# A change to a kernel

A Trainium2 kernel in Tile. Each change is traced through the code before it is run; then its result is given, and at the end why.

## The inputs

From the reference program:

~~~python
D_MODEL = 2048
BATCH = 1
SEQ = 256
DEPTH = 2
HEAD_DIM = 128
N_HEADS_DIFF = 4
DIFF_QK_DIM = 64
DIFF_V_DIM = 2 * DIFF_QK_DIM
DIFF_LAMBDA_STD = 0.1
N_HEADS_FOX = 6
FOX_HEAD_DIM = HEAD_DIM
FORGET_BIAS_MIN = 1.0
FORGET_BIAS_MAX = 4.0
N_HEADS_MLA = 6
MLA_Q_RANK = 512
MLA_KV_RANK = 256
MLA_NOPE_DIM = 128
MLA_ROPE_DIM = 64
MLA_QK_DIM = MLA_ROPE_DIM + MLA_NOPE_DIM
MLA_V_DIM = 128
MIX_WIDTH = N_HEADS_DIFF * DIFF_V_DIM + N_HEADS_FOX * FOX_HEAD_DIM + N_HEADS_MLA * MLA_V_DIM
D_FF = 4 * D_MODEL
ROPE_THETA = 500000.0
PARTIAL_ROT_DIM = DIFF_QK_DIM // 4
BLOCK_Q = 128
EPS = 1e-6
DIFF_Q_COLS = N_HEADS_DIFF * 2 * DIFF_QK_DIM
DIFF_V_COLS = N_HEADS_DIFF * DIFF_V_DIM
FOX_COLS = N_HEADS_FOX * FOX_HEAD_DIM
MLA_KV_DOWN_COLS = MLA_KV_RANK + MLA_ROPE_DIM
IN_SECTIONS = (DIFF_Q_COLS, DIFF_Q_COLS, DIFF_V_COLS,
               FOX_COLS, FOX_COLS, FOX_COLS, N_HEADS_FOX,
               MLA_Q_RANK, MLA_KV_DOWN_COLS)
_drawn_inputs = setup_inputs
def setup_inputs(seed: int = 0) -> dict:
    key = jax.random.key(seed)
    ks = jax.random.split(key, 24)
    def normal(k, shape, scale):
        return scale * jax.random.normal(k, shape, jnp.float32)
    def gain(k, dim):
        return 1.0 + normal(k, (DEPTH, dim), 0.05)
    L = DEPTH
    return {
        "x": normal(ks[0], (BATCH, SEQ, D_MODEL), 1.0),
        "norm_mix": gain(ks[1], D_MODEL),
        "w_in": normal(ks[2], (L, D_MODEL, IN_COLS), D_MODEL ** -0.5),
        "diff_q_norm": gain(ks[3], DIFF_QK_DIM),
        "diff_k_norm": gain(ks[4], DIFF_QK_DIM),
        "diff_lambda_q1": normal(ks[5], (L, DIFF_QK_DIM), DIFF_LAMBDA_STD),
        "diff_lambda_k1": normal(ks[6], (L, DIFF_QK_DIM), DIFF_LAMBDA_STD),
        "diff_lambda_q2": normal(ks[7], (L, DIFF_QK_DIM), DIFF_LAMBDA_STD),
        "diff_lambda_k2": normal(ks[8], (L, DIFF_QK_DIM), DIFF_LAMBDA_STD),
        "diff_subln": gain(ks[9], DIFF_V_DIM),
        "fox_q_norm": gain(ks[10], FOX_HEAD_DIM),
        "fox_k_norm": gain(ks[11], FOX_HEAD_DIM),
        "fox_forget_bias": jax.random.uniform(ks[12], (L, N_HEADS_FOX), jnp.float32,
                                              FORGET_BIAS_MIN, FORGET_BIAS_MAX),
        "mla_q_a_norm": gain(ks[13], MLA_Q_RANK),
        "mla_kv_a_norm": gain(ks[14], MLA_KV_RANK),
        "mla_w_q_up": normal(ks[15], (L, MLA_Q_RANK, N_HEADS_MLA * MLA_QK_DIM), MLA_Q_RANK ** -0.5),
        "mla_w_kv_up": normal(ks[16], (L, MLA_KV_RANK, N_HEADS_MLA * (MLA_NOPE_DIM + MLA_V_DIM)),
                              MLA_KV_RANK ** -0.5),
        "mla_q_norm": gain(ks[17], MLA_QK_DIM),
        "mla_k_norm": gain(ks[18], MLA_QK_DIM),
        "w_out": normal(ks[19], (L, MIX_WIDTH, D_MODEL), MIX_WIDTH ** -0.5),
        "norm_ffn": gain(ks[20], D_MODEL),
        "w_ff_up": normal(ks[21], (L, D_MODEL, D_FF), D_MODEL ** -0.5),
        "w_ff_down": normal(ks[22], (L, D_FF, D_MODEL), D_FF ** -0.5),
    }
def setup_inputs(seed=0):
    import zlib
    import numpy as np
    out = dict(_drawn_inputs(seed))
    spreads = {}
    factors = {'diff_k_norm': 2.669,
     'fox_q_norm': 5.121,
     'fox_k_norm': 5.241,
     'mla_q_a_norm': 8.0,
     'mla_kv_a_norm': 5.268,
     'mla_q_norm': 8.0,
     'mla_k_norm': 8.0}
    for name, (base, spread) in spreads.items():
        noise = np.random.default_rng([zlib.crc32(name.encode()), seed]).standard_normal(out[name].shape)
        drawn = base * np.exp(spread * noise) if base else spread * noise
        out[name] = __import__('jax').numpy.asarray(drawn.astype(out[name].dtype))
    for name, factor in factors.items():
        out[name] = (out[name] * factor).astype(out[name].dtype)
    return out
~~~

## The kernel

This version passes the check below. Parts that the changes do not touch are left out, as marked.

~~~python
import math
from collections import deque
from contextlib import ExitStack
import numpy as np
import concourse.bass as bass
import concourse.tile as tile
from concourse import mybir
from concourse._compat import with_exitstack
F32 = mybir.dt.float32
F32R = mybir.dt.float32r
BF16 = mybir.dt.bfloat16
I32 = mybir.dt.int32
AF = mybir.ActivationFunctionType
ALU = mybir.AluOpType
AX = mybir.AxisListType
P = 128
D_MODEL = 2048
SEQ = 256
DEPTH = 2
NK = D_MODEL // P
NT = SEQ // P
# ... lines 22 to 45 left out
WIDTH = {g: sum(b - a for a, b in cols) for g, cols in GROUPS.items()}
HEAD_ORDER = [10, 11, 12, 13, 14, 15, 4, 5, 6, 7, 8, 9, 0, 1, 2, 3]
PP = {}
_n = 0
for _name, _w in (("mix", 16), ("ffn", 16), ("qa", 4), ("kva", 2), ("fq", 1), ("fk", 1),
                  ("subln", 1), ("mqn", 1), ("mkn", 1)):
    PP[_name] = slice(_n, _n + _w)
    _n += _w
N_PP = _n
BC = {}
_n = 0
for _name, _w in (("dq", 64), ("dk", 64), ("mq", 64), ("mk", 64), ("fb", 6),
                  ("lq1", 64), ("lq2", 64), ("lk1", 64), ("lk2", 64)):
    BC[_name] = slice(_n, _n + _w)
    _n += _w
N_BC = _n
# ... lines 62 to 68 stand in the diff
        self.tasks = deque()
        self.rate = 1.25
        self.due = 0.0
    def add(self, *stages):
        self.tasks.extend(stages)
    def one(self):
        while self.tasks:
            try:
                return next(self.tasks[0])
            except StopIteration:
                self.tasks.popleft()
    def step(self):
        self.due = min(self.due + self.rate, 4.0)
        while self.due >= 1.0:
            self.due -= 1.0
            self.one()
    def finish(self):
        while self.tasks:
            self.one()
def side_by_side(stages, width=2):
    rest, active = deque(stages), []
    while rest or active:
        while rest and len(active) < width:
            active.append(rest.popleft())
        for a in list(active):
            try:
                next(a)
                yield
# ... lines 97 to 99 left out
def trunk_kernel(ctx: ExitStack, tc: tile.TileContext, ins: dict, out: bass.AP):
    nc = tc.nc
    cp = ctx.enter_context(tc.tile_pool(name="cp", bufs=1))
    wp = ctx.enter_context(tc.tile_pool(name="wp", bufs=3))
    hp = ctx.enter_context(tc.tile_pool(name="hp", bufs=8))
    ap = ctx.enter_context(tc.tile_pool(name="ap", bufs=2))
    sp = ctx.enter_context(tc.tile_pool(name="sp", bufs=2))
    ps_acc = ctx.enter_context(tc.tile_pool(name="ps_acc", bufs=4, space=bass.MemoryType.PSUM))
    ps_t = ctx.enter_context(tc.tile_pool(name="ps_t", bufs=4, space=bass.MemoryType.PSUM))
    def acc_tile(name):
# ... lines 110 to 117 stand in the diff
    def load_pp(l):
        pp[l] = sp.tile([P, N_PP], F32, tag="pp", name=f"pp{l}")
        nc.sync.dma_start(pp[l], ins["pp"][l])
    def load_bc(l):
        bc[l] = sp.tile([P, N_BC], F32, tag="bc", name=f"bc{l}", bufs=1)
        nc.sync.dma_start(bc[l], ins["bc"][l:l + 1, :].to_broadcast([P, N_BC]))
    zeros = cp.tile([P, 512], BF16, name="zeros")
    nc.vector.memset(zeros, 0.0)
    warm = t_tile("warm")
    for _ in range(WARM):
        mm(warm, zeros[:, :P], zeros, True, True)
# ... lines 129 to 135 stand in the diff
    ones_upto = cst[:, P:3 * P]
    pick = cst[:, 5 * P:]
    lfx = cp.tile([P, NT, P], F32, name="lfx")
    nc.gpsimd.memset(lfx, 0.0)
    half = []
    for j in range(4):
        h = cp.tile([P, SEQ], F32, name=f"half{j}")
        nc.gpsimd.memset(h, 0.0)
        half.append(h)
    def load_w(src, n, pieces=1):
        raw = wp.tile([P, 1024], F32, tag="wraw", name="wraw", bufs=5)
        hi = wp.tile([P, 1024], F32R, tag="whi", name="whi", bufs=3)
        lo = wp.tile([P, 1024], F32R, tag="wlo", name="wlo", bufs=3)
        for i in range(pieces):
            cols = slice(i * n // pieces, (i + 1) * n // pieces)
            nc.sync.dma_start(raw[:, cols], src[:, cols])
            nc.scalar.activation(hi[:, cols], raw[:, cols], AF.Copy)
            nc.vector.tensor_tensor(lo[:, cols], raw[:, cols], hi[:, cols], ALU.subtract)
        return hi, lo
    def parts_tile(tag, name):
        return hp.tile([P, 2, 2, SEQ], F32R, tag=tag, name=name)
    def split_to(dst, src, gain):
        if gain is None:
            nc.scalar.activation(dst[:, 0, :], src, AF.Copy)
            nc.vector.tensor_tensor(dst[:, 1, :], src, dst[:, 0, :], ALU.subtract)
        else:
            nc.scalar.activation(dst[:, 0, :], src, AF.Copy, scale=gain)
            nc.vector.scalar_tensor_tensor(dst[:, 1, :], src, gain, dst[:, 0, :], ALU.mult, ALU.subtract)
    def rsqrt_of(ss, n, spans, name):
        a = sp.tile([P, 48], F32, tag="rs_a", name=f"a_{name}")
        y = sp.tile([P, 48], F32, tag="rs_y", name=f"y_{name}", bufs=3)
        w = sp.tile([P, 48], F32, tag="rs_w", name=f"w_{name}")
        for sl, d in spans:
            nc.vector.tensor_scalar(a[:, sl], ss[:, sl], 1.0 / d, EPS, ALU.mult, ALU.add)
        nc.vector.tensor_scalar(y[:, :n].bitcast(I32), a[:, :n].bitcast(I32), -0.5, RSQRT_SEED, ALU.mult, ALU.add)
        for _ in range(3):
            nc.vector.tensor_tensor(w[:, :n], y[:, :n], y[:, :n], ALU.mult)
# ... lines 173 to 194 stand in the diff
                for i in range(2):
# ... lines 196 to 201 stand in the diff
            for i, (c, j) in enumerate(chunks):
                wk = w[:, off + i * P:off + (i + 1) * P]
                if w is hi:
# ... lines 205 to 213 stand in the diff
        k = 0
        for src, kk in loads:
            while k and any(j >= len(h_) for h_, j, _ in chunks[k:k + kk]):
# ... lines 217 to 228 stand in the diff
    def w_in_group(l, g, h, evacuate, then=lambda: None):
        n = WIDTH[g]
        loads = [(ins[f"w_{g}"][l, i], 2) for i in range(NK // 2)]
        acc = product([(h, k // 2, k % 2) for k in range(NK)], loads, n, g, pieces=2 if g == "mq" and l == 0 else 1)
        then()
# ... lines 234 to 240 stand in the diff
        for q_cols, k_cols, out in ((slice(0, P), slice(0, P), s[:, :P]), (slice(P, SEQ), slice(0, SEQ), s[:, P:3 * P])):
            for i, (q, k) in enumerate(zip(q_terms, k_terms)):
                mm(out, q[:, q_cols], k[:, k_cols], i == 0, i == n - 1 and decay is None)
            if decay is not None:
                mm(out, decay[0][:, q_cols], decay[1][:, k_cols], False, True)
        return s
    def exps(s):
        nm = sp.tile([P, 2], F32, tag="nm", name="nm", bufs=4)
        p = ap.tile([P, 3 * P], F32, tag="p", name="p", bufs=4)
        z = sp.tile([P, 2], F32, tag="z", name="z", bufs=4)
        for i, (cols, mask) in enumerate(((slice(0, P), cst[:, 4 * P:5 * P]), (slice(P, 3 * P), cst[:, 3 * P:5 * P]))):
            nc.vector.tensor_tensor_reduce(p[:, cols], s[:, cols], mask, -1.0, 3e38, ALU.add, ALU.min, nm[:, i:i + 1])
            nc.scalar.activation(p[:, cols], p[:, cols], AF.Exp, bias=nm[:, i:i + 1], scale=-1.0, accum_out=z[:, i:i + 1])
        r = sp.tile([P, 2], F32, tag="r", name="r", bufs=4)
# ... lines 255 to 260 left out
    def transposed_p(p):
        pt = t_tile("pt")
        for i in range(3):
            transpose_block(pt[:, i * P:(i + 1) * P], p[:, i * P:(i + 1) * P])
        pT = ap.tile([P, 3 * P], F32, tag="pT", name="pT", bufs=3)
        nc.scalar.copy(pT, pt[:, :3 * P])
        return pT
    def weighted_values(pT, v, dst):
        o = t_tile("o")
        mm(o[:, :SEQ], v[0], pT[:, :2 * P], True, False)
        mm(o[:, P:SEQ], v[1], pT[:, 2 * P:], False, True)
        split_to(dst, o[:, :SEQ], None)
    def heads_transposed(pairs):
        b = t_tile("qk")
        for i, blocks in enumerate(pairs):
            for t in range(NT):
                transpose_block(b[:, i * SEQ + t * P:i * SEQ + (t + 1) * P], blocks[t])
        return b
    def rotate(v, cos, sin, n, h):
        ta = sp.tile([P, 384], F32, tag="ra", name="ra", bufs=1)[:, :n * 2 * h].rearrange("p (n a h) -> p n a h", n=n, a=2)
        tb = sp.tile([P, 384], F32, tag="rb", name="rb", bufs=1)[:, :n * 2 * h].rearrange("p (n a h) -> p n a h", n=n, a=2)
        for i in range(2):
            nc.vector.tensor_tensor(ta[:, :, i, :], v[:, :, i, :], cos.unsqueeze(1).broadcast_to([P, n, h]), ALU.mult)
# ... lines 284 to 305 stand in the diff
        rs = None
        def model_scale():
            nonlocal rs
            rs = norm.scale()
        def scaled_copy(dst):
            def f(t, acc):
                nc.scalar.activation(dst(t), acc, AF.Copy, scale=rs[:, t:t + 1])
            return f
        mix = []
        def mix_slots():
            mix.extend(parts_tile("mt", f"mix{l}_{i}") for i in range(8))
        def mix_slot(i):
            return mix[i // 2][:, i % 2]
        qd = [ap.tile([P, 512], F32, tag="qd", name=f"qd{t}") for t in range(NT)]
        kvd = [ap.tile([P, 326], F32, tag="kvd", name=f"kvd{t}") for t in range(NT)]
        ss_d = sp.tile([P, 4], F32, tag="ss_d", name="ss_d")
        down = []
        def down_parts(src, off, gain):
            yield
            pt = t_tile("dt")
            for i in range(2):
                for t in range(NT):
                    transpose_block(pt[:, i * SEQ + t * P:i * SEQ + (t + 1) * P], src[t][:, off + i * P:off + (i + 1) * P])
            dt_ = parts_tile("mt", "down")
            for i in range(2):
                g0 = PP[gain].start + off // P + i
                split_to(dt_[:, i], pt[:, i * SEQ:(i + 1) * SEQ], par[:, g0:g0 + 1])
            down.append(dt_)
        w_in_group(l, "mq", h, scaled_copy(lambda t: qd[t]), model_scale)
        for t in range(NT):
            junk = sp.tile([P, 512], F32, tag="junk", name="junk")
            nc.scalar.activation(junk, qd[t], AF.Square, accum_out=ss_d[:, t:t + 1])
        bg.add(down_parts(qd, 0, "qa"), down_parts(qd, 256, "qa"))
# ... lines 339 to 341 left out
        if l == 0:
            nc.sync.dma_start(rope, ins["rope"])
        for t in range(NT):
            junk = sp.tile([P, 512], F32, tag="junk", name="junk")
            nc.scalar.activation(junk[:, :RANK_KV], kvd[t][:, :RANK_KV], AF.Square, accum_out=ss_d[:, 2 + t:3 + t])
        rs_d = rsqrt_of(ss_d, 4, [(slice(0, 2), RANK_Q), (slice(2, 4), RANK_KV)], "down")
        bg.add(down_parts(kvd, 0, "kva"))
        ss_m = sp.tile([P, 38], F32, tag="ss_m", name="ss_m")
        rope_ss = ss_m[:, :14].rearrange("p (t n) -> p t n", t=2)
        nope_ss = ss_m[:, 14:38].rearrange("p (t n) -> p t n", t=2)
        def head_sums(dst, src, n, d):
            sq = ap.tile([P, 512], F32, tag="sq", name="sq")
            nc.scalar.activation(sq[:, :n * d], src, AF.Square)
            nc.vector.tensor_reduce(dst, sq[:, :n * d].rearrange("p (n d) -> p n d", d=d), AX.X, ALU.add)
        for t in range(NT):
            junk = sp.tile([P, 512], F32, tag="junk", name="junk")
            nc.scalar.activation(junk[:, :64], kvd[t][:, RANK_KV:RANK_KV + 64], AF.Square, accum_out=rope_ss[:, t, 6:7])
        mq = [ap.tile([P, 1152], F32, tag="big", name=f"mq{t}") for t in range(NT)]
        for g in range(3):
            loads = [(ins["w_qup"][l, g, i], 2) for i in range(2)]
            acc = product([(down, k // 2, k % 2) for k in range(4)], loads, 384, "qup")
            for t in range(NT):
                cols = mq[t][:, g * 384:(g + 1) * 384]
                nc.scalar.activation(cols, acc[t][:, :384], AF.Copy, scale=rs_d[:, t:t + 1])
                if g == 0:
                    head_sums(rope_ss[:, t, :6], cols, 6, 64)
                else:
                    head_sums(nope_ss[:, t, 3 * g - 3:3 * g], cols, 3, P)
        while bg.tasks:
            bg.one()
        mk = [ap.tile([P, 768], F32, tag="mid", name=f"mk{t}", bufs=4) for t in range(NT)]
        mv = [ap.tile([P, 768], F32, tag="mv", name=f"mv{t}") for t in range(NT)]
        for g in range(4):
            dst = mk if g < 2 else mv
            acc = product([(down, 2, 0), (down, 2, 1)], [(ins["w_kvup"][l, g], 2)], 384, "kvup")
            for t in range(NT):
                cols = dst[t][:, g % 2 * 384:(g % 2 + 1) * 384]
                nc.scalar.activation(cols, acc[t][:, :384], AF.Copy, scale=rs_d[:, 2 + t:3 + t])
                if g < 2:
                    head_sums(nope_ss[:, t, 6 + 3 * g:9 + 3 * g], cols, 3, P)
        lam4 = sp.tile([P, 2, 64], F32, tag="lam4", name="lam4", bufs=1)
        lam2 = sp.tile([P, 4], F32, tag="lam2", name="lam2")
# ... lines 384 to 386 left out
        nc.vector.tensor_reduce(lam2[:, 0:2], lam4, AX.X, ALU.add)
# ... lines 388 to 390 left out
        nc.vector.tensor_scalar(lam, lam, lambda_init, None, ALU.add)
        gains = sp.tile([P, 3], F32, tag="gains", name="gains")
        g_f, g_m, g_o = (gains[:, i:i + 1] for i in range(3))
        nc.vector.tensor_scalar(g_f, par[:, PP["fq"]], par[:, PP["fk"]], SCALE_B, ALU.mult, ALU.mult)
        nc.vector.tensor_scalar(g_m, par[:, PP["mqn"]], par[:, PP["mkn"]], SCALE_C, ALU.mult, ALU.mult)
        nc.vector.tensor_scalar(g_o, par[:, PP["subln"]], 1.0 - lambda_init, None, ALU.mult)
        rope_g = sp.tile([P, 4, 64], F32, tag="rope_g", name="rope_g", bufs=1)
# ... lines 398 to 426 left out
        def latent_head(i):
# ... lines 428 to 432 left out
            if i % 2 == 0:
                qrb = t_tile("qrt")
# ... lines 435 to 439 left out
            yield
# ... lines 441 to 444 left out
            nc.scalar.activation(qT, b[:, :SEQ], AF.Copy, scale=g_m)
            nc.vector.tensor_copy(kT, b[:, SEQ:])
            yield
            p, r = exps(scores([qT, qr], [kT, krT]))
            normalised(p, r)
            yield
            pT = transposed_p(p)
            yield
            weighted_values(pT, [mv[t][:, i * P:(i + 1) * P] for t in range(NT)], mix_slot(i))
        mix_slots()
        bg.add(latent_rotation(), side_by_side([latent_head(i) for i in range(NH_C)]))
        cum = ap.tile([P, SEQ], BF16, tag="cum", name="cum", bufs=1)
        c_q = ap.tile([P, SEQ], BF16, tag="c_q", name="c_q", bufs=1)
        def forget_gates():
            zf = sp.tile([P, NT, 6], F32, tag="zf", name="zf")
            lf = sp.tile([P, NT, 6], F32, tag="lf", name="lf")
            ef = sp.tile([P, NT, 6], F32, tag="ef", name="ef")
            for t in range(NT):
                nc.vector.tensor_tensor(zf[:, t, :], kvd[t][:, 320:326], brd[:, BC["fb"]], ALU.add)
            nc.scalar.activation(ef, zf, AF.Abs)
            nc.scalar.activation(ef, ef, AF.Exp, scale=-1.0)
            yield
            af = sp.tile([P, NT, 6], F32, tag="af", name="af")
            bf = sp.tile([P, NT, 6], F32, tag="bf", name="bf")
            nc.vector.tensor_scalar(af, ef, 2.0, None, ALU.add)
# ... lines 470 to 473 left out
            for n in (17, 15, 13, 11, 9, 7, 5, 3):
                nc.vector.scalar_tensor_tensor(lf, lf, 1.0 / n, bf, ALU.add, ALU.mult)
                if n == 11:
                    yield
            nc.vector.scalar_tensor_tensor(lf, lf, 1.0, af, ALU.add, ALU.mult)
            nc.vector.tensor_scalar(zf, zf, 0.0, None, ALU.min)
            nc.vector.scalar_tensor_tensor(lf, lf, -2.0, zf, ALU.mult, ALU.add)
# ... lines 481 to 484 left out
            yield
            cb = t_tile("cum")
            mm(cb[:, :P], lfx[:, 0, :], upto, True, True)
            mm(cb[:, P:SEQ], lfx[:, 0, :], ones, True, False)
            mm(cb[:, P:SEQ], lfx[:, 1, :], upto, False, True)
            nc.vector.tensor_copy(cum, cb[:, :SEQ])
            rest = sp.tile([P, SEQ], F32, tag="rest", name="rest", bufs=1)
# ... lines 492 to 496 left out
            nc.vector.tensor_scalar(c_q, cum, pick[:, 0:1], pick[:, 1:2], ALU.mult, ALU.add)
            yield
        bg.add(forget_gates())
        fv = [ap.tile([P, 768], F32, tag="fv", name=f"fv{t}") for t in range(NT)]
        def fox_head(i, qk, rf):
# ... lines 502 to 508 left out
            nc.vector.tensor_scalar(c_k, cum, pick[:, 2 + 2 * i:3 + 2 * i], pick[:, 3 + 2 * i:4 + 2 * i], ALU.mult, ALU.add)
            yield
# ... lines 511 to 513 left out
            nc.scalar.activation(qT, b[:, :SEQ], AF.Copy, scale=g_f)
            nc.vector.tensor_copy(kT, b[:, SEQ:])
            yield
            p, r = exps(scores([qT], [kT], (c_q, c_k)))
            normalised(p, r)
            yield
            pT = transposed_p(p)
            yield
            weighted_values(pT, [fv[t][:, i * P:(i + 1) * P] for t in range(NT)], mix_slot(6 + i))
        def fox_half(s):
# ... lines 524 to 529 stand in the diff
            rf = rsqrt_of(ss, 12, [(slice(0, 12), P)], f"fox{s}")
            bg.add(side_by_side([fox_head(i, qk, rf) for i in range(3 * s, 3 * s + 3)]))
        w_in_group(l, "fv0", h, scaled_copy(lambda t: fv[t][:, :384]))
        fox_half(0)
        w_in_group(l, "fv1", h, scaled_copy(lambda t: fv[t][:, 384:]))
        fox_half(1)
        dqk = [ap.tile([P, 1152], F32, tag="big", name=f"dqk{t}")[:, :1024] for t in range(NT)]
        ss = sp.tile([P, 32], F32, tag="ss_a", name="ss_a")
        for a, g in enumerate(("dq", "dk")):
            w_in_group(l, g, h, scaled_copy(lambda t: dqk[t][:, a * 512:(a + 1) * 512]))
            for t in range(NT):
                head_sums(ss[:, t * 16 + 8 * a:t * 16 + 8 * a + 8], dqk[t][:, a * 512:(a + 1) * 512], 8, 64)
        ra = rsqrt_of(ss, 32, [(slice(0, 32), 64)], "diff")
        dv = [ap.tile([P, 768], F32, tag="mv", name=f"dv{t}")[:, :512] for t in range(NT)]
        def diff_rotation():
            for t in range(NT):
                v3 = dqk[t].rearrange("p (n d) -> p n d", d=64)
                for a in range(2):
# ... lines 548 to 551 left out
                    yield
                rotate(v3[:, :, :16].rearrange("p n (a h) -> p n a h", a=2), rope[:, t, 0:8], rope[:, t, 8:16], 16, 8)
                yield
        dpT = {}
        def diff_maps(i):
# ... lines 557 to 563 left out
            yield
            p1, r1 = exps(scores([half[j]], [kT]))
            yield
# ... lines 567 to 571 left out
            yield
            dpT[i] = transposed_p(p1)
        bg.add(diff_rotation(), side_by_side([diff_maps(i) for i in range(NH_A)]))
        w_in_group(l, "dv", h, scaled_copy(lambda t: dv[t]))
        osb = [ap.tile([P, 512], F32, tag="qd", name=f"osb{t}") for t in range(NT)]
        ss_o = sp.tile([P, 8], F32, tag="ss_o", name="ss_o")
        def diff_values(i):
            pT = dpT[i]
            o = t_tile("o")
            vi = slice(i * P, (i + 1) * P)
            mm(o[:, :P], pT[:, :P], dv[0][:, vi], True, True)
            mm(o[:, P:SEQ], pT[:, P:2 * P], dv[0][:, vi], True, False)
            mm(o[:, P:SEQ], pT[:, 2 * P:], dv[1][:, vi], False, True)
            for t in range(NT):
                junk = sp.tile([P, 512], F32, tag="junk", name="junk")
                nc.scalar.activation(junk[:, :P], o[:, t * P:(t + 1) * P], AF.Square, accum_out=ss_o[:, t * 4 + i:t * 4 + i + 1])
                nc.vector.tensor_copy(osb[t][:, vi], o[:, t * P:(t + 1) * P])
            yield
        def diff_outputs():
            ro = rsqrt_of(ss_o, 8, [(slice(0, 8), P)], "subln")
            yield
            for t in range(NT):
                o3 = osb[t].rearrange("p (n d) -> p n d", d=P)
                nc.vector.tensor_tensor(o3, o3, ro[:, t * 4:(t + 1) * 4].unsqueeze(2).broadcast_to([P, 4, P]), ALU.mult)
            yield
            for i in range(0, NH_A, 2):
                b = heads_transposed([[osb[t][:, (i + a) * P:(i + a + 1) * P] for t in range(NT)] for a in range(2)])
                for a in range(2):
                    split_to(mix_slot(12 + i + a), b[:, a * SEQ:(a + 1) * SEQ], g_o)
                yield
        bg.add(*(diff_values(i) for i in range(NH_A)), diff_outputs())
        if l + 1 < DEPTH:
            load_pp(l + 1)
# ... lines 605 to 630 stand in the diff
            yield
            rs_f = norm.scale()
            yield
            yield
            yield
            b = t_tile("rsb")
            for t in range(NT):
                diag = sp.tile([P, P], F32, tag="diag", name="diag")
                nc.vector.tensor_scalar(diag, ident, rs_f[:, t:t + 1], None, ALU.mult)
                mm(b[:, t * P:(t + 1) * P], ones, diag, True, True)
            for i in range(2):
# ... lines 642 to 648 stand in the diff
                cols = slice(i * SEQ, (i + 1) * SEQ)
                nc.scalar.copy(r[:, cols], u[i][:, SEQ:])
                nc.vector.tensor_tensor(r[:, cols], u[i][:, :SEQ], r[:, cols], ALU.add)
            nc.vector.scalar_tensor_tensor(r, r, 0.0, rsb2, ALU.max, ALU.mult)
            sqr = sp.tile([P, 512], F32, tag="sqr", name="sqr")
            r2_, s2_ = r.rearrange("p (c t) -> p c t", c=2), sqr.rearrange("p (c t) -> p c t", c=2)
            nc.scalar.activation(sqr, r, AF.Square)
# ... lines 656 to 693 stand in the diff
    for half in (8, 32):
        inv = np.float32(500000.0) ** (-np.arange(half, dtype=np.float32) / np.float32(half))
        ang = np.arange(SEQ, dtype=np.float32)[:, None] * inv.astype(np.float32)[None, :]
        parts += [np.cos(ang).astype(np.float32), np.sin(ang).astype(np.float32)]
    t = np.concatenate(parts, axis=1)
    return np.ascontiguousarray(t.reshape(NT, P, 80).transpose(1, 0, 2))
def _constants():
    i = np.arange(P)
    c = np.zeros((P, 5 * P + 14), np.float32)
    c[:, :P] = np.eye(P)
    c[:, P:2 * P] = 1.0
    c[:, 2 * P:3 * P] = i[:, None] <= i[None, :]
    c[:, 4 * P:5 * P] = np.where(i[None, :] <= i[:, None], 0.0, MASKED)
    r = np.where(i < 96, i % 32, 32)
# ... lines 708 to 712 left out
        pick[:, 3 + 2 * n] = r == n
    return c
def _blocked(w, rows, per):
    L, K, n = w.shape
    w = w.reshape(L, K // P, P, n)[:, rows]
    return np.ascontiguousarray(w.reshape(L, len(rows) // per, per, P, n).transpose(0, 1, 3, 2, 4)).reshape(
        L, len(rows) // per, P, per * n)
def _laid_out(a):
    L = DEPTH
# ... lines 722 to 727 stand in the diff
    w_in = np.asarray(a["w_in"])
    every = list(range(NK))
    for g, cols in GROUPS.items():
        w = np.concatenate([w_in[:, :, s:e] for s, e in cols], axis=2)
        d[f"w_{g}"] = _blocked(w, every, 2)
    w = np.asarray(a["mla_w_q_up"]).reshape(L, RANK_Q, NH_C, 192)
    w = np.concatenate([w[..., :64].reshape(L, RANK_Q, 384), w[..., 64:].reshape(L, RANK_Q, 768)], axis=2)
# ... lines 735 to 751 stand in the diff
        chunked(a["mla_kv_a_norm"], 2), chunked(a["fox_q_norm"], 1), chunked(a["fox_k_norm"], 1),
        chunked(a["diff_subln"], 1), chunked(np.asarray(a["mla_q_norm"])[:, 64:], 1),
        chunked(np.asarray(a["mla_k_norm"])[:, 64:], 1)], axis=2)
    d["bc"] = np.concatenate([
        np.asarray(a["diff_q_norm"]), np.asarray(a["diff_k_norm"]), np.asarray(a["mla_q_norm"])[:, :64],
        np.asarray(a["mla_k_norm"])[:, :64], np.asarray(a["fox_forget_bias"]), np.asarray(a["diff_lambda_q1"]),
        np.asarray(a["diff_lambda_q2"]), np.asarray(a["diff_lambda_k1"]), np.asarray(a["diff_lambda_k2"])], axis=1)
    return {k: np.ascontiguousarray(v) for k, v in d.items()}
def build(shapes):
# ... lines 761 to 767 stand in the diff
def kernel(**inputs):
    from concourse.bass_utils import run_bass_kernel_spmd
# ... lines 770 to 773 stand in the diff
~~~

## The check

Each version is built for the chip and then run in the instruction-level simulator with its race detector on. The run must end, and the outputs must be finite and agree with the reference within bounds. A version can fail by a data race, a semaphore race, a deadlock, NaN or inf, wrong values, a read of memory that it has not written, or a refusal by the build. The simulator fills memory that was never written with NaN and refuses most reads of bytes that still belong to an earlier tile. Tile gives a tile its slot at its first write; tiles of one tag take their slots in the order in which the code first writes them, while other ready work may be reordered; a deadlock over slots is found when the kernel is built.

## Change 1, to the kernel above

~~~diff
--- before.py
+++ after.py
@@ -62,7 +62,8 @@
 FB = 1024
 N_FB = D_FF // FB
 N_FC = FB // P
-N_EARLY = 8
+HALF = D_MODEL // 2
+N_EARLY = 12
 WARM = 12
 class Background:
     def __init__(self):
@@ -110,8 +111,16 @@
         return ps_acc.tile([P, 512], F32, tag="acc", name=name)
     def t_tile(name):
         return ps_t.tile([P, 512], F32, tag="t", name=name)
+    def in_order(ins):
+        tc.keep_in_program_order(ins)
     def mm(out, lhsT, rhs, start, stop):
-        nc.tensor.matmul(out, lhsT, rhs, start=start, stop=stop)
+        in_order(nc.tensor.matmul(out, lhsT, rhs, start=start, stop=stop))
+    def mm_same(out, lhsT, rhs, start, stop):
+        pe = nc.tensor
+        in_order(pe.add_instruction(mybir.InstMatmult(
+            start_tensor_calc=start, stop_tensor_calc=stop, ldweights=False, tile_size=(P, P), tile_position=(0, 0),
+            name=nc.get_next_instruction_name(), engine=mybir.EngineType.PE,
+            ins=[pe.lower_ap(rhs), pe.lower_ap(lhsT)], outs=[pe.lower_ap(out)])))
     bg = Background()
     pp = {}
     bc = {}
@@ -129,7 +138,7 @@
     one = sp.tile([P, 1], F32, tag="one", name="one")
     nc.scalar.activation(one, zeros[:, 0:1], AF.Exp)
     load_pp(0)
-    x = cp.tile([P, NK, SEQ], F32, name="x")
+    x = cp.tile([P, NT, D_MODEL], F32, name="x")
     cst = cp.tile([P, 5 * P + 14], F32, name="cst")
     rope = cp.tile([P, NT, 80], F32, name="rope")
     ident, ones, upto = (cst[:, i * P:(i + 1) * P] for i in range(3))
@@ -173,22 +182,32 @@
             nc.vector.scalar_tensor_tensor(w[:, :n], w[:, :n], -0.5, a[:, :n], ALU.mult, ALU.mult)
             nc.vector.scalar_tensor_tensor(y[:, :n], w[:, :n], 1.5, y[:, :n], ALU.add, ALU.mult)
         return y
-    class Norm:
+    class FirstNorm:
         def __init__(self, gain, name):
-            self.gain, self.name, self.h = gain, name, []
+            self.gain, self.name, self.parts = gain, name, []
             self.squares = ap.tile([P, 2 * SEQ], F32, tag="squares", name=f"squares_{name}", bufs=1)
-        def add(self, k):
-            if k % 2 == 0:
-                self.h.append(parts_tile("ht", "ht"))
-            split_to(self.h[k // 2][:, k % 2], x[:, k, :], self.gain[:, k:k + 1])
-            if k % 2 == 1:
-                pair = x[:, k - 1:k + 1, :].rearrange("p c t -> p (c t)")
-                if k == 1:
+        @property
+        def h(self):
+            return self
+        def __len__(self):
+            return NK // 2
+        def __getitem__(self, j):
+            if j == len(self.parts):
+                pair = sp.tile([P, 2, SEQ], F32, tag="xT", name="xT", bufs=4)
+                nc.sync.dma_start(pair, ins["xT"][:, 2 * j:2 * j + 2, :])
+                self.parts.append(parts_tile("ht", "ht"))
+                for i in range(2):
+                    split_to(self.parts[j][:, i], pair[:, i, :], self.gain[:, 2 * j + i:2 * j + i + 1])
+                pair = pair.rearrange("p c t -> p (c t)")
+                if j == 0:
                     nc.scalar.activation(self.squares, pair, AF.Square)
                 else:
                     sq = ap.tile([P, 512], F32, tag="sq", name="sq")
                     nc.scalar.activation(sq, pair, AF.Square)
                     nc.gpsimd.tensor_tensor(self.squares, self.squares, sq, ALU.add)
+                if j == 4:
+                    nc.sync.dma_start(cst, ins["cst"])
+            return self.parts[j]
         def scale(self):
             b = t_tile("ss")
             for t in range(NT):
@@ -196,6 +215,29 @@
                     mm(b[:, t:t + 1], self.squares[:, i * SEQ + t * P:i * SEQ + (t + 1) * P], ones[:, 0:1], i == 0, i == 1)
             ss = sp.tile([P, NT], F32, tag="ssm", name=f"ss_{self.name}")
             nc.vector.tensor_copy(ss, b[:, :NT])
+            return rsqrt_of(ss, NT, [(slice(0, NT), D_MODEL)], self.name)
+    class Norm:
+        def __init__(self, gain, name):
+            self.gain, self.name, self.h = gain, name, []
+            self.sums = sp.tile([P, NT, D_MODEL // 512], F32, tag="sums", name=f"sums_{name}")
+        def columns(self, c0, n):
+            for q in range(c0 // 512, (c0 + n) // 512):
+                for t in range(NT):
+                    junk = sp.tile([P, 512], F32, tag="junk", name="junk")
+                    nc.scalar.activation(junk, x[:, t, q * 512:(q + 1) * 512], AF.Square, accum_out=self.sums[:, t, q:q + 1])
+            for k in range(c0 // P, (c0 + n) // P, 2):
+                b = acc_tile("xt")
+                for i in range(2):
+                    for t in range(NT):
+                        transpose_block(b[:, i * SEQ + t * P:i * SEQ + (t + 1) * P], x[:, t, (k + i) * P:(k + i + 1) * P])
+                h = parts_tile("ht", "ht")
+                for i in range(2):
+                    split_to(h[:, i], b[:, i * SEQ:(i + 1) * SEQ], self.gain[:, k + i:k + i + 1])
+                self.h.append(h)
+                yield
+        def scale(self):
+            ss = sp.tile([P, NT], F32, tag="ssm", name=f"ss_{self.name}")
+            nc.vector.tensor_reduce(ss, self.sums, AX.X, ALU.add)
             return rsqrt_of(ss, NT, [(slice(0, NT), D_MODEL)], self.name)
     def product_t(acc, chunks, hi, lo, off, start, stop):
         for w in (hi, lo):
@@ -205,9 +247,25 @@
                     mm(acc, wk, c[:, j].rearrange("p a t -> p (a t)"), start and i == 0, False)
                 else:
                     mm(acc[:, :SEQ], wk, c[:, j, 0, :], False, stop and i == len(chunks) - 1)
-    def add_to_x(acc, k):
-        for i in (1, 0):
-            nc.vector.tensor_tensor(x[:, k, :], acc[:, i * SEQ:(i + 1) * SEQ], x[:, k, :], ALU.add)
+    def product_x(accs, chunk, hi, lo, off, start, stop):
+        c, j = chunk
+        for t in range(NT):
+            tokens = slice(t * P, (t + 1) * P)
+            cols = [(accs[t][b], slice(off + b * 512, off + (b + 1) * 512)) for b in range(len(accs[t]))]
+            once = mm
+            for w in (hi, lo):
+                for acc, cs in cols:
+                    once(acc, c[:, j, 0, tokens], w[:, cs], start and w is hi, False)
+                    once = mm_same
+            once = mm
+            for acc, cs in cols:
+                once(acc, c[:, j, 1, tokens], hi[:, cs], False, stop)
+                once = mm_same
+    def add_to_x(accs, c0):
+        for t in range(NT):
+            for b, acc in enumerate(accs[t]):
+                cols = x[:, t, c0 + b * 512:c0 + (b + 1) * 512]
+                nc.vector.tensor_tensor(cols, acc, cols, ALU.add)
     def product(chunks, loads, n, name, acc=None, start=True, stop=True, pieces=1):
         acc = acc or [acc_tile(f"{name}{t}") for t in range(NT)]
         nk = len(chunks)
@@ -217,12 +275,14 @@
                 bg.one()
             here = [(h_[j], i) for h_, j, i in chunks[k:k + kk]]
             hi, lo = load_w(src, kk * n, pieces if k == 0 else 1)
-            order = [(t, part, w) for part, w in ((0, hi), (1, hi), (0, lo)) for t in range(NT)]
-            for t, part, w in order:
-                for i in range(kk):
-                    c, j = here[i]
-                    mm(acc[t][:, :n], c[:, j, part, t * P:(t + 1) * P], w[:, i * n:(i + 1) * n],
-                       start and k + i == 0 and w is hi and part == 0, stop and k + i == nk - 1 and w is lo)
+            for i in range(kk):
+                c, j = here[i]
+                cols = slice(i * n, (i + 1) * n)
+                for t in range(NT):
+                    tokens = slice(t * P, (t + 1) * P)
+                    mm(acc[t][:, :n], c[:, j, 0, tokens], hi[:, cols], start and k + i == 0, False)
+                    mm_same(acc[t][:, :n], c[:, j, 0, tokens], lo[:, cols], False, False)
+                    mm(acc[t][:, :n], c[:, j, 1, tokens], hi[:, cols], False, stop and k + i == nk - 1)
             k += kk
             bg.step()
         return acc
@@ -234,7 +294,7 @@
         for t in range(NT):
             evacuate(t, acc[t][:, :n])
     def transpose_block(dst, src):
-        nc.tensor.transpose(dst, src, ident)
+        in_order(nc.tensor.transpose(dst, src, ident))
     def scores(q_terms, k_terms, decay=None):
         s = t_tile("s")
         n = len(q_terms)
@@ -284,22 +344,8 @@
             nc.vector.tensor_tensor(tb[:, :, i, :], v[:, :, i, :], sin.unsqueeze(1).broadcast_to([P, n, h]), ALU.mult)
         nc.vector.tensor_tensor(v[:, :, 0, :], ta[:, :, 0, :], tb[:, :, 1, :], ALU.subtract)
         nc.vector.tensor_tensor(v[:, :, 1, :], ta[:, :, 1, :], tb[:, :, 0, :], ALU.add)
-    class FirstInput:
-        def __init__(self, norm):
-            self.norm, self.n = norm, 0
-        def __len__(self):
-            return NK // 2
-        def __getitem__(self, j):
-            if j == self.n:
-                self.n += 1
-                nc.sync.dma_start(x[:, 2 * j:2 * j + 2, :], ins["xT"][:, 2 * j:2 * j + 2, :])
-                self.norm.add(2 * j)
-                self.norm.add(2 * j + 1)
-                if j == 4:
-                    nc.sync.dma_start(cst, ins["cst"])
-            return self.norm.h[j]
-    norm = Norm(pp[0][:, PP["mix"]], "mix0")
-    h = FirstInput(norm)
+    norm = FirstNorm(pp[0][:, PP["mix"]], "mix0")
+    h = norm.h
     for l in range(DEPTH):
         par = pp[l]
         lambda_init = 0.8 - 0.6 * math.exp(-0.3 * l)
@@ -524,6 +570,9 @@
             qk = [ap.tile([P, 768], F32, tag="mid", name=f"fqk{s}{t}", bufs=4) for t in range(NT)]
             ss = sp.tile([P, 12], F32, tag="ss_f", name="ss_f")
             for a, g in enumerate(("fq", "fk")):
+                if l == 0:
+                    cols = slice((2 * s + a) * 512, (2 * s + a + 1) * 512)
+                    nc.sync.dma_start(x[:, :, cols], ins["x"][:, :, cols])
                 w_in_group(l, f"{g}{s}", h, scaled_copy(lambda t: qk[t][:, a * 384:(a + 1) * 384]))
                 for t in range(NT):
                     head_sums(ss[:, t * 6 + 3 * a:t * 6 + 3 * a + 3], qk[t][:, a * 384:(a + 1) * 384], 3, P)
@@ -605,26 +654,26 @@
         norm = Norm(par[:, PP["ffn"]], f"ffn{l}")
         h = norm.h
         heads = [(mix[i // 2], i % 2) for i in range(16)]
-        for j in range(N_EARLY):
-            acc = acc_tile("wo")
-            for i in range(2):
-                product_t(acc, heads[6 * i:6 * i + 6], *load_w(ins["w_out_a"][l, j, i], 768), 0, i == 0, i == 1)
-                bg.step()
-            add_to_x(acc, j)
+        def out_columns(accs, w, c0, width, first, last, step=lambda: None):
+            per = 1024 // width
+            for i in range(first, last, per):
+                hi, lo = load_w(w(i // per), 1024)
+                for k in range(per):
+                    product_x(accs, heads[i + k], hi, lo, k * width, i + k == 0, i + k == 15)
+                step()
+        left = [[acc_tile("wo") for _ in range(2)] for _ in range(NT)]
+        w_left = lambda i: ins["w_out_a"][l, i]
+        out_columns(left, w_left, 0, HALF, 0, N_EARLY, bg.step)
         bg.finish()
-        for j in range(0, N_EARLY, 2):
-            w = load_w(ins["w_out_b"][l, j // 2], 1024)
-            for i in range(2):
-                acc = acc_tile("wo")
-                product_t(acc, heads[12:], *w, i * 512, True, True)
-                add_to_x(acc, j + i)
-                norm.add(j + i)
-        for j in range(N_EARLY, NK):
-            acc = acc_tile("wo")
-            for i in range(2):
-                product_t(acc, heads[8 * i:8 * i + 8], *load_w(ins["w_out_c"][l, j - N_EARLY, i], 1024), 0, i == 0, i == 1)
-            add_to_x(acc, j)
-            norm.add(j)
+        out_columns(left, w_left, 0, HALF, N_EARLY, 16)
+        add_to_x(left, 0)
+        bg.add(norm.columns(0, HALF))
+        for q in range(2):
+            c0 = HALF + q * 512
+            right = [[t_tile("wo")] for _ in range(NT)]
+            out_columns(right, lambda i: ins["w_out_b"][l, q, i], c0, 512, 0, 16, bg.step)
+            add_to_x(right, c0)
+            bg.add(norm.columns(c0, 512))
         rsb = sp.tile([P, 2, SEQ], F32, tag="rsb", name="rsb")
         rsb2 = rsb.rearrange("p a t -> p (a t)")
         def scale_rows():
@@ -642,7 +691,6 @@
                 nc.scalar.copy(rsb[:, i, :], b[:, :SEQ])
             yield
         bg.add(scale_rows())
-        h_chunks = [(h[k // 2], k % 2) for k in range(NK)]
         def squared(u, g):
             r = sp.tile([P, 512], F32, tag="junk", name="relu")
             for i in range(2):
@@ -656,38 +704,60 @@
             nc.scalar.activation(g[:, :, 0, :], r2_, AF.Square)
             nc.vector.tensor_tensor(g[:, :, 1, :], s2_, g[:, :, 0, :], ALU.subtract)
             yield
-        def up_block(fb):
+        def up_block(fb, bank):
             tiles = []
-            for j in range(N_FC // 2):
-                u = [t_tile("u") for _ in range(2)]
-                first = fb == 0 and j == 0
-                for i, half_k in ((0, 0), (1, 0), (0, 1), (1, 1)) if first else ((0, 0), (0, 1), (1, 0), (1, 1)):
-                    w = load_w(ins["w_up"][l, fb * N_FC + 2 * j + i, half_k], 1024)
-                    product_t(u[i], h_chunks[half_k * 8:half_k * 8 + 8], *w, 0, half_k == 0, half_k == 1)
-                    bg.step()
-                tiles.append(parts_tile("mt", "g"))
-                bg.add(squared(u, tiles[-1]))
+            per = 4 if fb == 0 else 1
+            for j in range(0, N_FC, per):
+                u = [bank("u") for _ in range(per)]
+                for half_k in range(2):
+                    for i in range(per):
+                        while len(h) < 4 * (half_k + 1):
+                            bg.one()
+                        w = load_w(ins["w_up"][l, fb * N_FC + j + i, half_k], 1024)
+                        chunks = [(h[k // 2], k % 2) for k in range(half_k * 8, half_k * 8 + 8)]
+                        product_t(u[i], chunks, *w, 0, half_k == 0, half_k == 1)
+                        bg.step()
+                for i in range(per):
+                    waiting.append(u[i])
+                    if len(waiting) == 2:
+                        tiles.append(parts_tile("mt", "g"))
+                        bg.add(squared(tuple(waiting), tiles[-1]))
+                        waiting.clear()
             return tiles
-        def down_block(fb, tiles):
+        waiting = []
+        def down_block(fb, tiles, first, second):
             nonlocal norm, h
             last = fb == N_FB - 1
+            bg.finish()
             if last and l + 1 < DEPTH:
                 norm = Norm(pp[l + 1][:, PP["mix"]], f"mix{l + 1}")
                 h = norm.h
-            bg.finish()
             chunks = [(tiles[k // 2], k % 2) for k in range(N_FC)]
-            for j in range(NK):
-                acc = acc_tile("dn")
-                product_t(acc, chunks, *load_w(ins["w_down"][l, fb, j], 1024), 0, True, True)
-                add_to_x(acc, j)
+            def block(bank, w, c0, width):
+                n, per = width // 512, 1024 // width
+                accs = [[bank("dn") for _ in range(n)] for _ in range(NT)]
+                for i in range(0, N_FC, per):
+                    hi, lo = load_w(w(i // per), 1024)
+                    for k in range(per):
+                        product_x(accs, chunks[i + k], hi, lo, k * width, i + k == 0, i + k == N_FC - 1)
+                    bg.step()
+                add_to_x(accs, c0)
                 if last and l + 1 < DEPTH:
-                    norm.add(j)
+                    bg.add(norm.columns(c0, width))
                 elif last:
-                    nc.sync.dma_start(out[j * P:(j + 1) * P, :], x[:, j, :])
-        g = up_block(0)
+                    for t in range(NT):
+                        nc.sync.dma_start(out[t * P:(t + 1) * P, c0:c0 + width], x[:, t, c0:c0 + width])
+            block(first, lambda i: ins["w_down_a"][l, fb, i], 0, HALF)
+            if last:
+                for q in range(2):
+                    block(second, lambda i: ins["w_down_c"][l, q, i], HALF + q * 512, 512)
+            else:
+                block(second, lambda i: ins["w_down_b"][l, fb, i], HALF, HALF)
+        banks = [t_tile, acc_tile]
+        g = up_block(0, banks[0])
         for fb in range(N_FB):
-            g_next = up_block(fb + 1) if fb + 1 < N_FB else None
-            down_block(fb, g)
+            g_next = up_block(fb + 1, banks[(fb + 1) % 2]) if fb + 1 < N_FB else None
+            down_block(fb, g, banks[fb % 2], banks[(fb + 1) % 2])
             g = g_next
 def _rope_table():
     parts = []
@@ -722,6 +792,7 @@
     x = np.asarray(a["x"])[0]
     d = {
         "xT": np.ascontiguousarray(x.T.reshape(NK, P, SEQ).transpose(1, 0, 2)),
+        "x": x.reshape(NT, P, D_MODEL).transpose(1, 0, 2),
         "cst": _constants(),
         "rope": _rope_table(),
     }
@@ -735,17 +806,15 @@
     d["w_qup"] = np.stack([_blocked(w[:, :, g * 384:(g + 1) * 384], [0, 1, 2, 3], 2) for g in range(3)], axis=1)
     w = np.asarray(a["mla_w_kv_up"]).reshape(L, RANK_KV, NH_C, 2, P).transpose(0, 1, 3, 2, 4).reshape(L, RANK_KV, 1536)
     d["w_kvup"] = np.stack([_blocked(w[:, :, g * 384:(g + 1) * 384], [0, 1], 2)[:, 0] for g in range(4)], axis=1)
-    w = np.asarray(a["w_out"]).reshape(L, NK, P, NK, P)[:, HEAD_ORDER]
-    early, late = w[:, :, :, :N_EARLY], w[:, :, :, N_EARLY:]
-    d["w_out_a"] = early[:, :12].reshape(L, 2, 6, P, N_EARLY, P).transpose(0, 4, 1, 3, 2, 5).reshape(L, N_EARLY, 2, P, 768)
-    d["w_out_b"] = early[:, 12:].reshape(L, 4, P, N_EARLY // 2, 2, P).transpose(0, 3, 2, 4, 1, 5).reshape(
-        L, N_EARLY // 2, P, 1024)
-    d["w_out_c"] = late.reshape(L, 2, 8, P, NK - N_EARLY, P).transpose(0, 4, 1, 3, 2, 5).reshape(
-        L, NK - N_EARLY, 2, P, 1024)
+    w = np.asarray(a["w_out"]).reshape(L, NK, P, D_MODEL)[:, HEAD_ORDER]
+    pairs = lambda v, n: v.reshape(L, n, 2, P, 2, 512).transpose(0, 4, 1, 3, 2, 5).reshape(L, 2, n, P, 1024)
+    d["w_out_a"] = w[..., :HALF]
+    d["w_out_b"] = pairs(w[..., HALF:], NK // 2)
     w = np.asarray(a["w_ff_up"]).reshape(L, 2, 8, P, D_FF // P, P)
     d["w_up"] = np.ascontiguousarray(w.transpose(0, 4, 1, 3, 2, 5)).reshape(L, D_FF // P, 2, P, 1024)
-    w = np.asarray(a["w_ff_down"]).reshape(L, N_FB, N_FC, P, NK, P)
-    d["w_down"] = w.transpose(0, 1, 4, 3, 2, 5).reshape(L, N_FB, NK, P, 1024)
+    w = np.asarray(a["w_ff_down"]).reshape(L, N_FB, N_FC, P, D_MODEL)
+    d["w_down_a"], d["w_down_b"] = w[..., :HALF], w[:, :-1, ..., HALF:]
+    d["w_down_c"] = pairs(w[:, -1, ..., HALF:], N_FC // 2)
     chunked = lambda v, n: np.asarray(v).reshape(L, n, P).transpose(0, 2, 1)
     d["pp"] = np.concatenate([
         chunked(a["norm_mix"], 16), chunked(a["norm_ffn"], 16), chunked(a["mla_q_a_norm"], 4),
@@ -761,7 +830,7 @@
     import concourse.bacc as bacc
     nc = bacc.Bacc("TRN2", target_bir_lowering=False, num_devices=1, dynamic_dma_scratch_size=1024)
     ins = {k: nc.dram_tensor(f"in_{k}", s, F32, kind="ExternalInput").ap() for k, s in shapes.items()}
-    out = nc.dram_tensor("out_0", (D_MODEL, SEQ), F32, kind="ExternalOutput").ap()
+    out = nc.dram_tensor("out_0", (SEQ, D_MODEL), F32, kind="ExternalOutput").ap()
     with tile.TileContext(nc) as tc:
         trunk_kernel(tc, ins, out)
     return nc
@@ -770,4 +839,4 @@
     arrays = _laid_out(inputs)
     nc = build({k: v.shape for k, v in arrays.items()})
     r = run_bass_kernel_spmd(nc, [{f"in_{k}": v for k, v in arrays.items()}], core_ids=[0])
-    return np.ascontiguousarray(r.results[0]["out_0"].T).reshape(1, SEQ, D_MODEL)
+    return r.results[0]["out_0"].reshape(1, SEQ, D_MODEL)
~~~

### Trace

1. Hunks in order.
 - `N_EARLY` 8 to 12, `HALF = 1024`.
 - `in_order`, `mm_same` (a matmul with `ldweights=False`); `mm` and `transpose_block` held in program order.
 - `x` becomes token-major, [P, 2, 2048] F32.
 - `FirstNorm` gets tag "xT" ([P, 2, 256] F32, `bufs=4`, pool sp) and keeps "squares". The new `Norm` gets tag "sums" in sp, acc banks for transposes, and "ht" slots.
 - `product_x`, `add_to_x`: four banks or two per block. `product`: order per chunk.
 - `x` is loaded by four DMAs in `fox_half`.
 - The output projection uses acc banks, then t banks. `up_block` and `down_block` alternate t and acc banks.
 - Host layouts: `w_out_a/b`, `w_down_a/b/c`, `x`, and an output of (256, 2048).

2. Reused weights. Does every `mm_same` follow a load of its own stationary operand? In `product`, `mm` uses `c[:, j, 0, tokens]` with hi and `mm_same` uses the same slice with lo. In `product_x`, `once = mm` is reset for each t and before part 1. With two banks the part-0 sequence is mm hi b0, same hi b1, same lo b0, same lo b1, all one stationary slice. `in_order` on all printed PE instructions keeps another stationary operand from coming between. The Trainium skill does not say how a 4-byte operand behaves when its load is suppressed. No printed line shows a wrong pairing.

3. Accumulation. In `product_x` with chunk 0, `start and w is hi` sets the start flag once per bank, and each acc tile is a whole bank of 512 F32. The PSUM page of the Trainium skill says that the first matmul clears the bits of its own bank only, so b1's start leaves b0 intact. The last part-1 matmul carries stop for each bank. Closed.

4. Weight indices. `w_out_a` is [L, 16, 128, 1024], read as `[l, i]` for i = 0..15. `pairs` gives [L, 2, 8, 128, 1024]; i = 0, 2, .., 14 gives `i // 2` = 0..7, with offsets 0 and 512 for the two heads. `w_down_b` has fb 0..6, and the last fb = 7 takes `w_down_c` with index 0..3. `product_t` for the up projection keeps its layout. All fit.

5. Who writes `x` before its first read? `(2 * s + a) * 512` gives 0, 512, 1024, 1536, so all columns are loaded in layer 0. The first read is `add_to_x(left, 0)`, later in the code. `cst` is loaded at j = 4, and `squares` meets `ones` in `scale()` only after the product. The new `Norm.scale` reads `sums` columns 0..3, written by the three `columns` calls (2 + 1 + 1 column groups). Closed.

6. Could t slots deadlock in `up_block(0)`? `columns(0, HALF)` and `columns(1024, 512)` yield 4 and 2 times and drain inside the eight steps of each right block, so `len(h)` is 6 on entry. Calls 1 and 2 give h[6] and h[7], calls 3 to 6 walk `scale_rows` through four yields, and call 7 writes `rsb`. At 1.25 calls a step, call 7 comes after step 5 or 6, which is after u[0] or u[1] ends its second half. All four t slots are then held by u[0..3], and the in-order PE waits at `rsb`. u[0] is already complete on PE, and its readers `nc.scalar.copy(r[:, cols], u[i][:, SEQ:])` and the add into `r` need no `rsb2`. They can run early and release u[0], although `squared` is written later. The wait closes.

7. Other slots. While `left` holds four acc banks, the printed background work uses t banks. In the last `down_block`, first is acc and second is t; `columns` takes acc after `add_to_x` has released it. In layer 1 `product` holds two acc banks, leaving two for "xt". The ht slots of the ffn norm are last read in `up_block(7)`, ahead of the mix1 transposes. No cycle appears.

8. SBUF space. The passing version uses `dynamic_dma_scratch_size=1024`. The SBUF page of the Trainium skill gives 224 KiB active per partition, 229376 bytes; less 1024 of scratch, if that is a figure per partition, 228352. The printed tiles come near this, so bytes are added:
 - cp: zeros 1024, x 16384, cst 2616, rope 640, lfx 1024, half 4096: 25784.
 - wp: 5·4096 + 3·4096 + 3·4096 = 45056.
 - hp: ht and mt, each 8·4096: 65536.
 - ap: squares 2048, qd 4096, kvd 2608, sq 4096, p 6144, pT 4608, big 9216, mid 12288, mv 6144, cum 512, c_q 512, fv 6144: 58416.
 - sp before the change: bc 2072, pp 344, rsqrt tiles 1344, ra and rb 3072, junk 4096, lam4 512, rope_g 1024, rest 1024, diag 1024, rsb 4096, sqr 4096, gate tiles 480, remaining small ones about 930: about 24110.
 The sum before the change is about 218900.

9. What is added and what is freed? "xT" adds 4·2048 = 8192 and "sums" 2·32 = 64. `x` stays at 16384, "squares" stays in `FirstNorm` at 2048, and no tag is removed. The printed sum becomes about 227160, leaving about 1190 bytes of 228352, or 2220 if no scratch at all is reserved.

10. Does the part left out fit in that? The declarations of `qT`, `kT`, `krT` and `c_k` are left out. `qT` and `kT` are each written from 256 PSUM columns (`nc.scalar.activation(qT, b[:, :SEQ], ...)`, `nc.vector.tensor_copy(kT, b[:, SEQ:])`). As F32, matching the F32 `half[j]` that multiplies `kT` in `scores`, each takes 1024 bytes a slot. One slot apiece is 2048, past 1190. At the ap pool's default of two slots they are 4096, past both figures. `krT`, `c_k` and the remaining work tiles come on top. The room before the change was about 9450 bytes, which holds such tiles; the 8256 added take nearly all of it. The reading would fail only if these tiles share printed tags or are narrower, which the lines left out would decide.

11. Weighing. The indices, accumulation flags, first writes and bank alternation close. The riskiest new accesses otherwise are the `mm_same` matmuls, held by `in_order`, and the `rsb` wait, freed by u[0]'s reads. The first fault met is at build: the "xT" tag with four slots of 2 KiB pushes the SBUF sum over the partition size once the undisplayed head tiles are counted. The forecast is a refusal for lack of space, with doubt left by the undisplayed tags.

Verdict before the run: the build refuses it (chance of passing: 32 in 100).

### Result

The version was refused by the build.

~~~text
ValueError: Not enough space for pool "sp" with 32.34375 kb per partition, max_allocated=0 in MemoryType.SB. There was 25.59375 kb per partition left
  Pool allocated at kernel.py:107
  line 840, in kernel: nc = build({k: v.shape for k, v in arrays.items()})
  line 835, in build: trunk_kernel(tc, ins, out)
~~~

## Trying a fix

Step 9 found it: "xT" adds 8192 bytes to "sp", and "sums" 64. The message asks 32.34375 kb where 25.59375 remain, 6.75 over; one "xT" slot would free only 6. `x` is idle until `fox_half`, so its eight 512-column pieces can stage all pairs.

~~~diff
--- before.py
+++ after.py
@@ -194,5 +194,5 @@
         def __getitem__(self, j):
             if j == len(self.parts):
-                pair = sp.tile([P, 2, SEQ], F32, tag="xT", name="xT", bufs=4)
+                pair = x[:, j // 4, j % 4 * 512:(j % 4 + 1) * 512].rearrange("p (c t) -> p c t", c=2)
                 nc.sync.dma_start(pair, ins["xT"][:, 2 * j:2 * j + 2, :])
                 self.parts.append(parts_tile("ht", "ht"))
~~~

Without "xT", "sp" needs 24.34375 kb of 25.59375, leaving 1.25. The eight pieces of `x` are disjoint, and the loads in `fox_half` come after the first product has traced every reader, so Tile makes them wait for those reads. No slot is added. The doubt lies in what the refusal hid: the reused weights of `mm_same` and the t slots in `up_block(0)`, where step 6 holds. Chance of passing: 85 in 100.

The patched version stopped with an error in the simulator.

~~~text
NotImplementedError: I-133 is a Matmult that does not load its weights (ldweights=False), and the simulator holds none it can use. It needs an earlier load at the same tile_position with the same shape, dtype, is_transpose and perf_mode, and since then no load that overlaps that tile or has another tile_size, dtype or mode. With a perf_mode a load takes every column of its partitions: a later load on those partitions replaces it, whatever its column position. It never uses 4-byte weights, a load of other than 128 partitions with no tile_position, or weights across a MATMUL_MX or a matmul with an Indirect operand.
~~~

### A second try, on top of the first

The first cause held: the space refusal is gone, and a second fault that it hid now shows. I-133 is a matmul with `ldweights=False`, and the message rules out 4-byte weights for such reuse. `mm_same` builds it, and every caller, `product` and `product_x`, passes a slice of a `parts_tile`, which is F32R, 4 bytes wide. The order that `in_order` keeps cannot help, because the width excludes every such call; the doubt in step 2 was the fault. Each of these matmuls therefore has to load its own stationary operand. Narrower weights would lose the hi and lo split, so the cure belongs in `mm_same`, where one patch mends all call sites: it issues an ordinary `mm`, with the same operands, flags and program order.

~~~diff
--- before.py
+++ after.py
@@ -117,9 +117,5 @@
         in_order(nc.tensor.matmul(out, lhsT, rhs, start=start, stop=stop))
     def mm_same(out, lhsT, rhs, start, stop):
-        pe = nc.tensor
-        in_order(pe.add_instruction(mybir.InstMatmult(
-            start_tensor_calc=start, stop_tensor_calc=stop, ldweights=False, tile_size=(P, P), tile_position=(0, 0),
-            name=nc.get_next_instruction_name(), engine=mybir.EngineType.PE,
-            ins=[pe.lower_ap(rhs), pe.lower_ap(lhsT)], outs=[pe.lower_ap(out)])))
+        mm(out, lhsT, rhs, start, stop)
     bg = Background()
     pp = {}
~~~

No matmul then asks for weights already held; `mm` already takes the same F32R slices as operands in `product`. The sums, start flags and program order stay as traced, and no tile or byte is added. The doubt lies in everything after I-133, which has not yet run: the staging in `x`, the new weight layouts, the alternating banks and the token-major output. Steps 3 to 7 support the new weight layouts and the alternating banks. Chance of passing: 85 in 100.

The patched version passed the check.

The run confirms both patches together: the pools fit, and the simulation ends with outputs within bounds; the patched version was not run on a chip. The faults are cured, not hidden. Given up is the reuse of loaded weights: `mm_same` now only calls `mm`, so the switch `once = mm_same` in `product_x` no longer changes anything. The loads of `x` in `fox_half` now also wait for the readers of the staged pairs.

## Why change 1 failed

The first rule, from the message, is that a pool must fit in what the earlier pools leave. Before the change the transposed input landed in `x` itself, so it took no bytes in "sp".

The second rule, from the simulator's message, is that a matmul that skips its load needs usable weights already held, and that 4-byte weights are never used so. Before the change every printed matmul went through `mm`, which left the load on. Program order kept the pairing right but could not make the weights usable.

On a chip. The build refuses this version, so no program exists and nothing reaches a chip.

The trace in hindsight. The forecast was right, for the real cause; step 9 decided it with `"xT" adds 4·2048 = 8192`.

Step 10 rested on a guess about left-out tiles: `As F32, matching the F32 half[j]`. The refusal settles only the total. Before the change "sp" needed 8256 bytes less than 33120, or 24864, against 26208 left. So the real margin was 1344 bytes, where the printed tiles alone had suggested about 9450.

Step 2 raised the doubt over a 4-byte operand whose load is suppressed, and then passed on because no pairing was wrong. The first try's run showed that this was a second fault, hidden by the refusal. Step 11's `held by in_order` was therefore false: order alone did not make those matmuls valid. The wait in step 6 held in the patched version.

To carry over. When a change adds a tag to a pool of a nearly full SBUF, multiply slot bytes by slots and compare with the room left; here four 2 KiB slots exceeded a margin of 1344 bytes. When a matmul skips its weight load, check the width of the weights as well as the order.
